# A change to a kernel

A Trainium2 kernel in Tile for eight cores. Each change is traced through the code before it is run; then its result is given, and at the end why.

## The inputs

From the reference program:

~~~python
D_MODEL = 1024
BATCH = 1
SEQ = 512
DEPTH = 2
N_A = DEPTH // 2
N_B = DEPTH - N_A
MIX_W = D_MODEL
MEM_W = D_MODEL
IN_W = MIX_W + MEM_W
POOL_WINDOWS = (2, 4, 8, 16)
N_POOL = len(POOL_WINDOWS)
POOL_C = MIX_W // N_POOL
DIFF_HEADS = 4
DIFF_HD = 128
DIFF_VD = 2 * DIFF_HD
Q_BLOCK = 128
SUBLN_EPS = 1e-5
ROPE_THETA = 500000.0
ROT_DIM = DIFF_HD // 4
N_MEM = 256
MEM_HEADS = 4
MEM_HD = MEM_W // MEM_HEADS
D_FF = ((8 * D_MODEL // 3 + 255) // 256) * 256
NORM_EPS = 1e-6
kernel_name = "yoco_pool_diffattn_memory_block"
_drawn_inputs = setup_float32
def setup_float32(seed: int = 0) -> dict:
    key = jax.random.key(0)
    ks = jax.random.split(key, 24)
    f32 = jnp.float32
    def nrm(k, shape, fan_in):
        return jax.random.normal(k, shape, f32) * (fan_in ** -0.5)
    def gain(k, shape):
        return 1.0 + 0.02 * jax.random.normal(k, shape, f32)
    return {
        "x": jax.random.normal(ks[0], (BATCH, SEQ, D_MODEL), f32),
        "mem": jax.random.normal(ks[1], (BATCH, N_MEM, D_MODEL), f32),
        "w_in": nrm(ks[2], (DEPTH, D_MODEL, IN_W), D_MODEL),
        "w_out": nrm(ks[3], (DEPTH, IN_W, D_MODEL), IN_W),
        "g_mix": gain(ks[4], (DEPTH, D_MODEL)),
        "g_ffn": gain(ks[5], (DEPTH, D_MODEL)),
        "w_gate": nrm(ks[6], (DEPTH, D_MODEL, D_FF), D_MODEL),
        "w_up": nrm(ks[7], (DEPTH, D_MODEL, D_FF), D_MODEL),
        "w_down": nrm(ks[8], (DEPTH, D_FF, D_MODEL), D_FF),
        "g_mem": gain(ks[9], (DEPTH, D_MODEL)),
        "w_mem_kv": nrm(ks[10], (DEPTH, D_MODEL, 2 * MEM_W), D_MODEL),
        "pool_w": nrm(ks[11], (N_A, N_POOL, POOL_C, POOL_C), POOL_C),
        "pool_scale": 1.0 + 0.1 * jax.random.normal(ks[12], (N_A, MIX_W), f32),
        "g_kv": gain(ks[13], (D_MODEL,)),
        "w_kv": nrm(ks[14], (D_MODEL, DIFF_HEADS * 2 * DIFF_HD + DIFF_HEADS * DIFF_VD), D_MODEL),
        "lam_q1": 0.1 * jax.random.normal(ks[15], (N_B, DIFF_HD), f32),
        "lam_k1": 0.1 * jax.random.normal(ks[16], (N_B, DIFF_HD), f32),
        "lam_q2": 0.1 * jax.random.normal(ks[17], (N_B, DIFF_HD), f32),
        "lam_k2": 0.1 * jax.random.normal(ks[18], (N_B, DIFF_HD), f32),
        "g_subln": gain(ks[19], (N_B, DIFF_VD)),
        "g_final": gain(ks[20], (D_MODEL,)),
    }
def setup_float32(seed=0):
    import zlib
    import numpy as np
    out = dict(_drawn_inputs(seed))
    spreads = {}
    factors = {'g_mix': 3.506,
     'g_ffn': 2.816,
     'g_mem': 8.0,
     'g_kv': 4.97,
     'g_subln': 8.0,
     'g_final': 2.945}
    for name, (base, spread) in spreads.items():
        noise = np.random.default_rng([zlib.crc32(name.encode()), seed]).standard_normal(out[name].shape)
        drawn = base * np.exp(spread * noise) if base else spread * noise
        out[name] = __import__('jax').numpy.asarray(drawn.astype(out[name].dtype))
    for name, factor in factors.items():
        out[name] = (out[name] * factor).astype(out[name].dtype)
    return out
def setup_inputs():
    return {k: jnp.asarray(v).astype(jnp.bfloat16) for k, v in setup_float32(0).items()}
~~~

## The kernel

This version passes the check below. Parts that the changes do not touch are left out, as marked.

~~~python
import math
import ml_dtypes
import numpy as np
import concourse.bass as bass
from concourse import mybir
BF = mybir.dt.bfloat16
F32 = mybir.dt.float32
HF = mybir.dt.float16
ACTF = mybir.ActivationFunctionType
OP = mybir.AluOpType
AX = mybir.AxisListType
GROUPS = [list(range(8))]
EIGHT = ("core_a", "core_b", "hbm")
FOUR = ("core_a", "core_b")
NEG = -1.0e30
LAM_INIT = 0.8 - 0.6 * math.exp(-0.3)
FT = ((0, 128), (128, 128), (256, 96))
def input_shard_spec():
    return {
        "w_gate": (None, None, EIGHT),
        "w_up": (None, None, EIGHT),
        "w_down": (None, EIGHT, None),
        "pool_w": (None, FOUR, None, None),
# ... lines 24 to 41 stand in the diff
        g, s = pid // 2, pid % 2
        w = 2 ** (g + 1)
        i = np.arange(128)[:, None]
        t = np.arange(128)[None, :]
        eye = (i == t).astype(np.float32)
        band = ((i <= t) & (i > t - w)).astype(np.float32)
        pd = band / w - eye
        pf = band / np.minimum(t + 1, w) - eye
        po = (i - 128 > t - w).astype(np.float32) / w
        out[pid, :, 0:128] = pf if s == 0 else pd
        out[pid, :, 128:256] = pd
        if s == 1:
            out[pid, 0:16, 256:384] = po[112:128]
# ... lines 55 to 58 left out
def _const_rope():
# ... lines 60 to 64 left out
    for pid in range(8):
        s = pid % 2
        for i, tab in enumerate((cos, sin)):
            full[pid, :, i, 0:512] = tab
            for hf in range(2):
                b = hf * 256 + s * 128
                full[pid, :, i, 512 + hf * 128:640 + hf * 128] = tab[:, b:b + 128]
    return full.astype(np.float16)
def kernel(tc, ins, outs):
    nc = tc.nc
    out = outs[0]
    V, A, P, PE, SP = nc.vector, nc.scalar, nc.gpsimd, nc.tensor, nc.sync
    pid = nc.partition_id()
# ... lines 78 to 83 stand in the diff
    ET = mybir.EngineType
    with tc.sbuf_pool(name="wts", bufs=1) as wp, tc.sbuf_pool(name="work", bufs=2) as kp, tc.psum_pool(
        name="ps", bufs=1
    ) as pp, tc.manual_schedule(engines={ET.PE, ET.Activation, ET.DVE, ET.Pool, ET.SP}):
        st1_cm = tc.sbuf_pool(name="st1", bufs=1)
        sp = st1_cm.__enter__()
        cur = {"pool": wp}
        def W(shape, dt, name):
            return cur["pool"].tile(shape, dt, name=name)
        def S1(shape, dt, name):
            return sp.tile(shape, dt, name=name)
        def mm(shape, name, dt=F32):
            return pp.tile(shape, dt, name=name, tag="mm", bufs=6)
        def hp(shape, name, dt=F32):
            return pp.tile(shape, dt, name=name, tag="hp", bufs=2)
        def gate(dma, after):
            if after is not None:
                tc.add_manual_dep(dma.ins, after.ins.name, SYNC, reason="pace bulk load")
        def kpd(ap):
            return ap.rearrange("(k p) d -> p k d", p=128)
        def bc(ap, n):
            return ap.unsqueeze(2).to_broadcast([ap.shape[0], ap.shape[1], n])
        def cols(t, src, j, after=None):
            gate(SP.dma_start(out=t[:, :, j * 256:(j + 1) * 256], in_=kpd(src[:, bass.ds(grp * 256 + j * 1024, 256)])), after)
        def rows(t, src, j, after=None):
            gate(SP.dma_start(out=t[:, 2 * j:2 * j + 2, :], in_=kpd(src[bass.ds(grp * 256 + j * 1024, 256), :])), after)
        x, mem = ins["x"], ins["mem"]
# ... lines 111 to 118 stand in the diff
            epst[e] = W([128, 1], F32, f"eps{i}")
            V.memset(epst[e][:], e)
        vecs = W([32, 128], BF, "vecs")
        vecs2 = W([28, 128], BF, "vecs2")
        for r0, nm in ((0, "g_mix"), (16, "g_mem")):
            SP.dma_start(out=vecs[r0:r0 + 16, :], in_=ins[nm][:, :].rearrange("l (k p) -> (l k) p", p=128))
        x_raw = S1([128, 2, 1024], BF, "x_raw")
        for t in range(2):
            SP.dma_start(out=x_raw[:, t, :], in_=x[0, bass.ds(par * 128 + t * 256, 128), :])
        w_mkv0 = S1([128, 8, 512], BF, "w_mkv0")
        w_in0 = S1([128, 8, 512], BF, "w_in0")
        cols(w_mkv0, ins["w_mem_kv"][0], 0)
        xh_raw = S1([32, 1024], BF, "xh_raw")
# ... lines 132 to 140 left out
        cc_t = W([128, 768], BF, "cc_t")
        SP.dma_start(out=cc_t[:], in_=d_core[bass.ds(pid, 1), :, :].rearrange("a p f -> (a p) f"))
        w_pool = S1([128, 2, 256], BF, "w_pool")
        SP.dma_start(out=w_pool[:], in_=kpd(ins["pool_w"][0, 0]))
        w_out0 = S1([128, 4, 1024], BF, "w_out0")
        rows(w_out0, ins["w_out"][0], 1)
        rows(w_out0, ins["w_out"][0], 0)
        xo = S1([32, 2, 1024], BF, "xo")
        for q in range(4):
            P.dma_start(out=xo[(q % 2) * 16:(q % 2) * 16 + 16, q // 2, :], in_=x[0, bass.ds(pid * 16 + q * 128, 16), :])
        def ffn_tiles(l):
            return [W([128, 8, 352], BF, f"wg{l}"), W([128, 8, 352], BF, f"wu{l}"), W([128, 3, 1024], BF, f"wd{l}")]
        def load_col(w, i, src, after=None):
            gate(SP.dma_start(out=w[i][:], in_=kpd(src)), after)
        def load_d(w, l, after=None):
            gate(SP.dma_start(out=w[2][:, 0:2, :], in_=kpd(ins["w_down"][l, 0:256, :])), after)
# ... lines 157 to 179 stand in the diff
            def xchg(dst, src, **kw):
                sem = semq.pop(0)
                inc = cc.remote_dma_broadcast_einops(dst, src, remote_sem=sem, **kw)
                cc.wait_inc(sem, inc, acquire=[dst])
            def rstd_of(ss, n, eps, name):
                r = kp.tile([ss.shape[0], 1], F32, name=name)
                A.activation(r[:], ss, ACTF.Ln, bias=epst[eps][0:ss.shape[0], :], scale=1.0 / n)
                A.activation(r[:], r[:], ACTF.Exp, scale=-0.5)
                return r
            def row_ss(raw, rows, name, on_dve):
                sq = kp.tile([rows, 1024], BF, name="sqj" + ("v" if on_dve else "a"), bufs=1)
                ss = kp.tile([rows, 1], F32, name="ss_" + name, bufs=1)
                if on_dve:
                    V.scalar_tensor_tensor(sq[:], raw, 1.0, raw, OP.mult, OP.mult, accum_out=ss[:])
                else:
                    A.activation(sq[:], raw, ACTF.Square, accum_out=ss[:])
                return ss
            def row_scale(raw, r, rows):
                xn = kp.tile([rows, 1024], HF, name="xnj", tag="xnj", bufs=3)
                V.tensor_scalar(xn[:], raw, r[:], None, OP.mult)
                return xn
            def row_tr(xn, rows, name):
                tp = mm([128, 8, rows], name, HF)
                for k in range(8):
                    PE.transpose(tp[:, k, :], xn[:, k * 128:(k + 1) * 128], identh[0:rows, 0:rows])
                return tp
            memT1 = W([128, 8, 256], HF, "memT1")
            memT0 = S1([128, 8, 256], HF, "memT0")
            xT = S1([128, 8, 288], HF, "xT")
            gA = W([128, 32], F32, "gA")
            gB = W([128, 28], F32, "gB")
            G_MIX1, G_MEM0, G_MEM1 = gA[:, 8:16], gA[:, 16:24], gA[:, 24:32]
            G_FFN = (gB[:, 0:8], gB[:, 8:16])
            G_KV = gB[:, 16:24]
            def evac(dst, tp, g, lo, hi, n):
                V.tensor_tensor(dst[:, lo:hi, :], tp[:, lo:hi, :], bc(g[:, lo:hi], n), op=OP.mult)
            def evac_act(dst, tp, g, lo, hi):
                for k in range(lo, hi):
                    A.activation(dst[:, k, :], tp[:, k, :], ACTF.Copy, scale=g[:, k:k + 1])
            ss0 = row_ss(mem_raw[:, 0, :], 128, "m0", False)
            ss1 = row_ss(mem_raw[:, 1, :], 128, "m1", True)
            r0 = rstd_of(ss0[:], 1024.0, 1e-6, "rm0")
# ... lines 222 to 225 left out
            tm0 = row_tr(m0n, 128, "tm0")
            r1 = rstd_of(ss1[:], 1024.0, 1e-6, "rm1")
            m1n = row_scale(mem_raw[:, 1, :], r1, 128)
            tm1 = row_tr(m1n, 128, "tm1")
            sx0 = row_ss(x_raw[:, 0, :], 128, "x0", False)
            evac(memT0[:, :, 0:128], tm0, G_MEM0, 0, 8, 128)
            rx0 = rstd_of(sx0[:], 1024.0, 1e-6, "rx0")
            x0n = row_scale(x_raw[:, 0, :], rx0, 128)
            tx0 = row_tr(x0n, 128, "tx0")
            sx1 = row_ss(x_raw[:, 1, :], 128, "x1", False)
            rx1 = rstd_of(sx1[:], 1024.0, 1e-6, "rx1")
            evac(memT0[:, :, 128:256], tm1, G_MEM0, 0, 5, 128)
# ... lines 238 to 243 stand in the diff
            def mem_kv(mT, w, l):
                km = W([128, 2, 256], HF, f"km{l}")
                vm = W([128, 2, 256], HF, f"vm{l}")
                ps = mm([128, 2, 256], "kvps")
                for dt in range(2):
                    for k in range(8):
                        PE.matmul(ps[:, dt, :], lhsT=w[:, k, dt * 128:(dt + 1) * 128], rhs=mT[:, k, :], start=k == 0, stop=k == 7)
                A.copy(km[:], ps[:])
                yield km, vm
                ps = mm([128, 2, 256], "kvps")
                for mt in range(2):
                    for k in range(8):
                        PE.matmul(ps[:, mt, :], lhsT=mT[:, k, mt * 128:(mt + 1) * 128], rhs=w[:, k, 256:512], start=k == 0, stop=k == 7)
                A.copy(vm[:], ps[:])
                yield km, vm
            g = mem_kv(memT0, w_mkv0, 0)
            km0, vm0 = next(g)
            def softmax(sc, n, name):
                nmx = kp.tile([128, 1], F32, name="nmx_" + name)
                V.tensor_reduce(nmx[:], sc, AX.X, OP.max, negate=True)
                p = kp.tile([128, n], HF, name=f"p_{name}")
                l = kp.tile([128, 1], F32, name="l_" + name)
                A.activation(p[:], sc, ACTF.Exp, bias=nmx[:], accum_out=l[:])
                r = kp.tile([128, 1], F32, name="rl_" + name)
                V.reciprocal(r[:], l[:])
                return p, r
            def mem_attn(qT, km, vm, dst, name):
                sc = mm([128, 256], "msc")
                for dt in range(2):
                    PE.matmul(sc[:], lhsT=qT[:, dt, :], rhs=km[:, dt, :], start=dt == 0, stop=dt == 1)
                p, r = softmax(sc[:], 256, "m" + name)
                V.tensor_scalar(p[:], p[:], r[:], None, OP.mult)
                yield
                tp = mm([128, 2, 128], "mpt", HF)
                for mt in range(2):
                    PE.transpose(tp[:, mt, :], p[:, mt * 128:(mt + 1) * 128], identh[:])
                pT = kp.tile([128, 2, 128], HF, name="mpT")
                V.tensor_copy(pT[:], tp[:])
                yield
                o = mm([128, 2, 128], "mo")
                for dt in range(2):
                    for mt in range(2):
# ... lines 286 to 353 stand in the diff
                hg = hsrc
                if g is not None:
                    hgt = kp.tile([128, 8, 32], F32, name="hg")
                    V.tensor_tensor(hgt[:], hsrc, bc(g, 32), op=OP.mult)
                    hg = hgt[:]
                if keep is not None:
                    V.tensor_copy(keep[:], hsrc)
                yield
                ss = hp([128, 32], "ss")
                for k in range(8):
                    PE.matmul(ss[:], lhsT=ones, rhs=sq[:, k, :], start=k == 0, stop=k == 7)
                r = kp.tile([128, 32], F32, name="nr")
                A.activation(r[:], ss[:], ACTF.Ln, bias=epst[1e-6][:])
                A.activation(r[:], r[:], ACTF.Exp, scale=-0.5)
                xn = kp.tile([128, 16, 8, 2], HF, name="nxn")
                V.tensor_tensor(
                    xn[:].rearrange("p t k q -> p k q t"),
                    hg.rearrange("p k (q t) -> p k q t", q=2),
                    r[:].rearrange("p (q t) -> p q t", q=2).unsqueeze(1).to_broadcast([128, 8, 2, 16]),
                    op=OP.mult,
                )
                xchg(dst[:], xn[:].rearrange("p t k q -> p (t k q)"), repeat="R p c -> S p R c")
                yield
# ... lines 377 to 383 stand in the diff
                    PE.matmul(ps[:, k, :], lhsT=xo[:, h, k * 128:(k + 1) * 128], rhs=ident[0:32, 0:32], start=k == 0, stop=False, skip_group_check=True)
                yield
                for k in range(8):
                    mk["fs", h] = PE.matmul(ps[:, k, :], lhsT=recv0[h][:, k * 128:(k + 1) * 128], rhs=sel4, start=False, stop=k == 7, skip_group_check=True)
                yield from norm_part(ps[:], G_FFN[0], xgf[h], keep=h1[h])
            def mix_sum(h, hold, hn):
                ps = hp([128, 8, 32], "msum")
                for k in range(8):
                    PE.matmul(ps[:, k, :], lhsT=recv1[h][:, k * 128:(k + 1) * 128], rhs=sel4, start=True, stop=True)
                V.tensor_tensor(hn[:], ps[:], hold[:], op=OP.add)
                yield from norm_part(hn[:], G_FFN[1], xgf[h])
            def ffn_sum(h, hold, hn):
                ps = hp([128, 8, 32], "fsum")
                for q in range(2):
                    for k in range(8):
                        PE.matmul(ps[:, k, q * 16:(q + 1) * 16], lhsT=recvf[h][:, q, k * 128:(k + 1) * 128], rhs=sel8, start=True, stop=True)
                V.tensor_tensor(hn[:], ps[:], hold[:], op=OP.add)
                yield from norm_part(hn[:], None, xg1[h])
            def ffn(h, w, split=False):
                wg, wu, wd = w
                act = kp.tile([128, 3, 256], BF, name="act")
                xv = toks(xgf[h])
# ... lines 406 to 418 left out
                send = kp.tile([128, 2, 1024], HF, name="sendf")
                dps = {}
                for q in range(2):
                    for n in range(2):
                        dps[q, n] = mm([128, 512], "dps")
                for i, (f0, fs) in enumerate(FT):
                    for q in range(2):
                        for n in range(2):
                            last = PE.matmul(dps[q, n][:], lhsT=act[0:fs, i, q * 128:(q + 1) * 128], rhs=wd[0:fs, i, n * 512:(n + 1) * 512], start=i == 0, stop=i == 2, skip_group_check=True)
                    if i == 1 and split:
                        yield last
                for q in range(2):
                    for n in range(2):
# ... lines 432 to 450 stand in the diff
            w_kv = W([128, 8, 512], BF, "w_kv")
            w_in1 = W([128, 8, 512], BF, "w_in1")
            w_out1 = W([128, 4, 1024], BF, "w_out1")
            ffn1 = ffn_tiles(1)
            kT = W([128, 2, 512], HF, "kT")
# ... lines 456 to 468 stand in the diff
            cols(w_kv, ins["w_kv"], 1, m0)
# ... lines 470 to 476 stand in the diff
            m2 = next(fa)
            cols(w_in1, ins["w_in"][1], 1, m2)
            cols(w_in1, ins["w_in"][1], 0, m2)
# ... lines 480 to 487 stand in the diff
            V.tensor_reduce(lams[:], prod[:], AX.X, OP.add)
            A.activation(lams[:], lams[:], ACTF.Exp)
# ... lines 490 to 504 stand in the diff
                rps = mm([32, 2, n], "rps")
                for c in range(2):
                    PE.matmul(rps[:, c, :], lhsT=perm, rhs=dst[:, c, :], start=True, stop=True)
                cosb = rope[:, 0, col:col + n].unsqueeze(1).to_broadcast([32, 2, n])
                sinb = rope[:, 1, col:col + n].unsqueeze(1).to_broadcast([32, 2, n])
                t1 = kp.tile([32, 2, n], HF, name="rt1" + name)
                t2 = kp.tile([32, 2, n], HF, name="rt2" + name)
                V.tensor_tensor(t1[:], dst[0:32], cosb, op=OP.mult)
                V.tensor_tensor(t2[:], rps[:], sinb, op=OP.mult)
                V.tensor_tensor(dst[0:32], t1[:], t2[:], op=OP.add)
            def mixer1(h):
                xv = toks(xg1[h])
                b = h * 256
                n = b + 256
                nk = n // 128
                mixT = kp.tile([128, 4, 128], HF, name="mixT")
                qd = kp.tile([128, 2, 128], HF, name="qd")
                qm = kp.tile([128, 2, 128], HF, name="qm")
                kps = mm([128, 2, 256], "kps")
                for c in range(2):
# ... lines 525 to 646 stand in the diff
~~~

## The check

Each version is built for the chip and then run in the instruction-level simulator with its race detector on. The run must end, and the outputs must be finite and agree with the reference within bounds. A version can fail by a data race, a semaphore race, a deadlock, NaN or inf, wrong values, a read of memory that it has not written, or a refusal by the build. The simulator fills memory that was never written with NaN and refuses most reads of bytes that still belong to an earlier tile. Tile gives a tile its slot at its first write; tiles of one tag take their slots in the order in which the code first writes them, while other ready work may be reordered; a deadlock over slots is found when the kernel is built. The race detector takes semaphore waits and drains, with what follows from them, as order. Queue order serves between TensorE's matmuls and transposes, except in the row-tile case below; on another engine it does not order a compute instruction's write after an earlier compute instruction's read, whatever the distance. It also counts as data races, when nothing orders them, two engines on one PSUM bank and 32-partition quadrant, reads included; two matmuls from different row tiles of one tiling mode into one bank and quadrant; and two Pool instructions in which different Q7 cores both read or both write the same 16 partitions, the cores being counted from each operand's start partition. A wait on an engine's compute instruction covers its earlier compute instructions. Most reads of SBUF or PSUM bytes last written under another tensor's name are refused, padding included.

## Change 1, to the kernel above

~~~diff
--- before.py
+++ after.py
@@ -24,18 +24,23 @@
         "pool_scale": (None, FOUR),
     }
 def _const_shared():
-    c = np.zeros((128, 128 + 32 + 32 + 32 + 128 + 32), np.float32)
+    c = np.zeros((128, 128 + 32 + 16 + 128 + 32 + 8 * 128), np.float32)
     c[:, 0:128] = np.eye(128)
+    c[:, 176:304] = 1.0 / 1024.0
+    for j in range(16):
+        c[j + 16, 304 + j] = -1.0
+        c[j, 304 + 16 + j] = 1.0
     for r in range(8):
         for p in range(16):
             c[r * 16 + p, 128 + (r % 2) * 16 + p] = 1.0
             c[r * 16 + p, 160 + p] = 1.0
-            c[r * 16 + p, 192 + 16 + p] = 1.0
-    c[:, 224:352] = 1.0 / 1024.0
-    for j in range(16):
-        c[j + 16, 352 + j] = -1.0
-        c[j, 352 + 16 + j] = 1.0
+            for ch in range(4):
+                for q in range(2):
+                    c[r * 16 + p, 336 + (ch * 2 + q) * 128 + ch * 32 + q * 16 + p] = 1.0
     return c.astype(ml_dtypes.bfloat16)
+def _const_quad():
+    i = np.arange(128)
+    return (((i[:, None] % 32) == (i[None, :] % 32)) / 1024.0).astype(np.float32)
 def _const_core():
     out = np.zeros((8, 128, 768), np.float32)
     for pid in range(8):
@@ -78,6 +83,7 @@
     grp = pid // 2
     par = pid % 2
     d_shared = nc.inline_tensor(_const_shared(), name="c_shared")
+    d_quad = nc.inline_tensor(_const_quad(), name="c_quad")
     d_core = nc.inline_tensor(_const_core(), name="c_core")
     d_rope = nc.inline_tensor(_const_rope(), name="c_rope")
     SYNC = mybir.DependencyInfo(mybir.DependencyClass.Sync, mybir.DependencyReason.DATA)
@@ -111,8 +117,8 @@
         mem_raw = S1([128, 2, 1024], BF, "mem_raw")
         for t in range(2):
             A.dma_start(out=mem_raw[:, t, :], in_=mem[0, t * 128:(t + 1) * 128, :])
-        cs = W([128, 384], BF, "cs")
-        A.dma_start(out=cs[:], in_=d_shared[:, :])
+        cs = W([128, 1360], BF, "cs")
+        A.dma_start(out=cs[:, 0:336], in_=d_shared[:, 0:336])
         A.preload_act_table_set("natural_log_exp_and_others")
         epst = {}
         for i, e in enumerate((1e-6, 1e-5)):
@@ -157,23 +163,24 @@
             gate(SP.dma_start(out=w[2][0:96, 2, :], in_=ins["w_down"][l, 256:352, :]), after)
         w_mkv1 = W([128, 8, 512], BF, "w_mkv1")
         cols(w_mkv1, ins["w_mem_kv"][1], 0)
-        cols(w_mkv1, ins["w_mem_kv"][1], 1)
         ffn0 = ffn_tiles(0)
         load_col(ffn0, 0, ins["w_gate"][0])
+        load_col(ffn0, 1, ins["w_up"][0])
         ident = cs[:, 0:128]
         identh = W([128, 128], HF, "identh")
         V.tensor_copy(identh[:], ident)
         sel4 = cs[:, 128:160]
         sel8 = cs[:, 160:176]
-        selq = [cs[:, 160:192], cs[:, 192:224]]
-        ones = cs[:, 224:352]
-        perm = cs[:, 352:384]
+        ones = cs[:, 176:304]
+        perm = cs[:, 304:336]
+        selp = [cs[:, 336 + i * 128:464 + i * 128] for i in range(8)]
+        quad = W([128, 128], F32, "quad")
         recv0 = [W([128, 1024], HF, f"recv0{h}") for h in range(2)]
         recvf = [W([128, 2, 1024], HF, f"recvf{h}") for h in range(2)]
         recv1 = [W([128, 1024], HF, f"recv1{h}") for h in range(2)]
         xgf = [W([128, 8, 256], HF, f"xgf{h}") for h in range(2)]
         xg1 = [W([128, 8, 256], HF, f"xg1{h}") for h in range(2)]
-        fin_g = [W([128, 2, 1024], BF, f"fin_g{h}") for h in range(2)]
+        fin_g = [W([128, 8, 256], BF, f"fin_g{h}") for h in range(2)]
         bufs = [t[:] for t in recv0 + recvf + recv1 + xgf + xg1 + fin_g]
         with tc.collective(replica_groups=GROUPS, shared_outs=bufs, sems=16) as cc:
             semq = list(cc.sems)
@@ -238,6 +245,8 @@
             evac_act(memT0[:, :, 128:256], tm1, G_MEM0, 5, 8)
             x1n = row_scale(x_raw[:, 1, :], rx1, 128)
             tx1 = row_tr(x1n, 128, "tx1")
+            ssh = row_ss(xh_raw[:], 32, "xh", False)
+            rh = rstd_of(ssh[:], 1024.0, 1e-6, "rh")
             evac(xT[:, :, 0:128], tx0, gA[:, 0:8], 0, 8, 128)
             evac(xT[:, :, 128:256], tx1, gA[:, 0:8], 0, 5, 128)
             evac_act(xT[:, :, 128:256], tx1, gA[:, 0:8], 5, 8)
@@ -286,68 +295,92 @@
                         PE.matmul(o[:, dt, :], lhsT=vm[:, mt, dt * 128:(dt + 1) * 128], rhs=pT[:, mt, :], start=mt == 0, stop=mt == 1)
                 A.copy(dst, o[:])
                 yield
-            q0 = S1([128, 2, 256], HF, "q0")
-            qps = mm([128, 2, 256], "qps")
-            for dt in range(2):
-                for k in range(8):
-                    PE.matmul(qps[:, dt, :], lhsT=w_in0[:, k, 256 + dt * 128:384 + dt * 128], rhs=xT[:, k, 0:256], start=k == 0, stop=k == 7)
-            V.tensor_scalar(q0[:], qps[:], 0.0625, None, OP.mult)
-            ssh = row_ss(xh_raw[:], 32, "xh", False)
-            rh = rstd_of(ssh[:], 1024.0, 1e-6, "rh")
-            xhn = row_scale(xh_raw[:], rh, 32)
+            def out_proj(mixT, w, dst):
+                send = kp.tile([128, 1024], HF, name="send1")
+                ps = [mm([128, 512], "ops") for _ in range(2)]
+                def part(kts, first):
+                    for n in range(2):
+                        for i, kt in enumerate(kts):
+                            mk["ops"] = PE.matmul(ps[n][:], lhsT=mixT[:, kt, :], rhs=w[:, kt, n * 512:(n + 1) * 512], start=first and i == 0, stop=not first and i == 1, skip_group_check=True)
+                part((2, 3), True)
+                yield
+                part((0, 1), False)
+                V.tensor_copy(send[:, 0:512], ps[0][:])
+                A.copy(send[:, 512:1024], ps[1][:])
+                xchg(dst[:], send[:], rearrange="R (S p) f -> S (R p) f")
+                yield
+            mk = {}
             mix0 = S1([128, 4, 256], HF, "mix0")
             u = S1([128, 2, 256], HF, "u")
-            ups = mm([128, 2, 256], "ups")
+            uh = S1([32, 256], HF, "uh")
+            def q_tile(t):
+                ps = mm([128, 2, 128], "qps")
+                for dt in range(2):
+                    for k in range(8):
+                        PE.matmul(ps[:, dt, :], lhsT=w_in0[:, k, 256 + dt * 128:384 + dt * 128], rhs=xT[:, k, t * 128:(t + 1) * 128], start=k == 0, stop=k == 7)
+                q = S1([128, 2, 128], HF, f"q0{t}")
+                A.activation(q[:], ps[:], ACTF.Copy, scale=0.0625)
+                return q
             def u_tile(t):
+                ps = mm([128, 256], "ups")
                 for k in range(8):
-                    PE.matmul(ups[:, t, :], lhsT=xT[:, k, t * 128:(t + 1) * 128], rhs=w_in0[:, k, 0:256], start=k == 0, stop=k == 7)
-            u_tile(0)
-            th_ = row_tr(xhn, 32, "txh")
-            ma = [mem_attn(q0[:, :, t * 128:(t + 1) * 128], km0, vm0, mix0[:, 2:4, t * 128:(t + 1) * 128], f"0{t}") for t in range(2)]
-            for m in ma:
-                next(m)
-            u_tile(1)
-            evac(xT[:, :, 256:288], th_, gA[:, 0:8], 0, 8, 32)
-            A.copy(u[:], ups[:])
+                    PE.matmul(ps[:], lhsT=xT[:, k, t * 128:(t + 1) * 128], rhs=w_in0[:, k, 0:256], start=k == 0, stop=k == 7)
+                A.copy(u[:, t, :], ps[:])
+            def pool_tile(t):
+                pl = kp.tile([128, 2, 128], HF, name="pl")
+                ps = mm([128, 2, 128], "plps")
+                for ct in range(2):
+                    c0 = ct * 128
+                    PE.matmul(ps[:, ct, :], lhsT=u[:, t, c0:c0 + 128], rhs=cc_t[:, t * 128:(t + 1) * 128], start=True, stop=False)
+                    PE.matmul(ps[:, ct, :], lhsT=uh[:, c0:c0 + 128], rhs=cc_t[0:32, 256 + t * 128:384 + t * 128], start=False, stop=True)
+                V.tensor_copy(pl[:], ps[:])
+                return pl
+            def pool_out(t, pl):
+                ps = mm([128, 2, 128], "yps")
+                for et in range(2):
+                    for ct in range(2):
+                        PE.matmul(ps[:, et, :], lhsT=w_pool[:, ct, et * 128:(et + 1) * 128], rhs=pl[:, ct, :], start=ct == 0, stop=ct == 1)
+                sl = slice(t * 128, (t + 1) * 128)
+                A.activation(mix0[:, 0, sl], ps[:, 0, :], ACTF.Copy, scale=gB[:, 24:25])
+                V.tensor_scalar(mix0[:, 1, sl], ps[:, 1, :], gB[:, 25:26], None, OP.mult)
+            def mattn0(t, q):
+                return mem_attn(q[:], km0, vm0, mix0[:, 2:4, t * 128:(t + 1) * 128], f"0{t}")
+            q00 = q_tile(0)
+            xhn = row_scale(xh_raw[:], rh, 32)
+            txh = row_tr(xhn, 32, "txh")
             evac(memT1[:, :, 0:128], tm0, G_MEM1, 0, 8, 128)
-            uh = S1([32, 256], HF, "uh")
+            evac(xT[:, :, 256:288], txh, gA[:, 0:8], 0, 8, 32)
+            next(g)
+            evac(memT1[:, :, 128:256], tm1, G_MEM1, 0, 8, 128)
+            ma0 = mattn0(0, q00)
+            next(ma0)
             uhps = mm([32, 256], "uhps")
             for k in range(8):
                 PE.matmul(uhps[:], lhsT=xT[:, k, 256:288], rhs=w_in0[:, k, 0:256], start=k == 0, stop=k == 7)
             A.copy(uh[:], uhps[:])
             vt2 = hp([128, 28], "vt2", BF)
             PE.transpose(vt2[:], vecs2[:], ident[0:28, 0:28])
-            for m in ma:
-                next(m)
             V.tensor_copy(gB[:], vt2[:])
+            u_tile(0)
+            next(ma0)
+            q01 = q_tile(1)
+            pl0 = pool_tile(0)
+            next(ma0)
+            pool_out(0, pl0)
+            po0 = out_proj(mix0[:, :, 0:128], w_out0, recv0[0])
+            next(po0)
+            next(po0)
+            ma1 = mattn0(1, q01)
+            next(ma1)
+            u_tile(1)
+            g = mem_kv(memT1, w_mkv1, 1)
             next(g)
-            pl = S1([128, 2, 256], HF, "pl")
-            plps = mm([128, 2, 256], "plps")
-            for ct in range(2):
-                c0 = ct * 128
-                for t in range(2):
-                    o = plps[:, ct, t * 128:(t + 1) * 128]
-                    PE.matmul(o, lhsT=u[:, t, c0:c0 + 128], rhs=cc_t[:, t * 128:(t + 1) * 128], start=True, stop=False)
-                    PE.matmul(o, lhsT=uh[:, c0:c0 + 128], rhs=cc_t[0:32, 256 + t * 128:384 + t * 128], start=False, stop=True)
-            V.tensor_copy(pl[:], plps[:])
-            for m in ma:
-                next(m)
-            yps = mm([128, 2, 256], "yps")
-            for et in range(2):
-                for ct in range(2):
-                    PE.matmul(yps[:, et, :], lhsT=w_pool[:, ct, et * 128:(et + 1) * 128], rhs=pl[:, ct, :], start=ct == 0, stop=ct == 1)
-            A.activation(mix0[:, 0, :], yps[:, 0, :], ACTF.Copy, scale=gB[:, 24:25])
-            V.tensor_scalar(mix0[:, 1, :], yps[:, 1, :], gB[:, 25:26], None, OP.mult)
-            def out_proj(mixT, w, dst, src_name):
-                send = kp.tile([128, 1024], HF, name=src_name, tag="send1")
-                for n in range(2):
-                    ps = mm([128, 512], "ops")
-                    for i, kt in enumerate((2, 3, 0, 1)):
-                        PE.matmul(ps[:], lhsT=mixT[:, kt, :], rhs=w[:, kt, n * 512:(n + 1) * 512], start=i == 0, stop=i == 3)
-                    (V.tensor_copy if n == 0 else A.copy)(send[:, n * 512:(n + 1) * 512], ps[:])
-                xchg(dst[:], send[:], rearrange="R (S p) f -> S (R p) f")
-            for t in range(2):
-                out_proj(mix0[:, :, t * 128:(t + 1) * 128], w_out0, recv0[t], "send0")
+            next(ma1)
+            pl1 = pool_tile(1)
+            next(ma1)
+            pool_out(1, pl1)
+            po1 = out_proj(mix0[:, :, 128:256], w_out0, recv0[1])
+            next(po1)
             def norm_part(hsrc, g, dst, keep=None):
                 sq = kp.tile([128, 8, 32], BF, name="nsq")
                 A.activation(sq[:], hsrc, ACTF.Square)
@@ -377,7 +410,6 @@
             def toks(xg):
                 return xg[:].rearrange("p r c -> p (r c)").rearrange("p (t k q) -> p k q t", k=8, q=2)
             h1 = [W([128, 8, 32], F32, f"h1{h}") for h in range(2)]
-            mk = {}
             def first_sum(h):
                 ps = hp([128, 8, 32], "fs0")
                 for k in range(8):
@@ -432,19 +464,17 @@
                         (V.tensor_copy if n == 0 else A.copy)(send[:, q, n * 512:(n + 1) * 512], dps[q, n][:])
                 xchg(recvf[h][:], send[:], rearrange="R (S p) q f -> S (R p) q f")
                 yield last
-            evac_act(memT1[:, :, 128:256], tm1, G_MEM1, 0, 4)
-            evac(memT1[:, :, 128:256], tm1, G_MEM1, 4, 8, 128)
             f0, f1 = first_sum(0), first_sum(1)
             next(f0)
-            next(f1)
-            g = mem_kv(memT1, w_mkv1, 1)
+            next(f0)
+            cols(w_mkv1, ins["w_mem_kv"][1], 1, mk["fs", 0])
+            SP.dma_start(out=cs[:, 336:1360], in_=d_shared[:, 336:1360])
+            SP.dma_start(out=quad[:], in_=d_quad[:, :])
+            next(po1)
             next(f0)
             next(f1)
-            load_col(ffn0, 1, ins["w_up"][0], mk["fs", 0])
-            next(f0)
-            next(g)
             next(f1)
-            km1, vm1 = next(g)
+            next(f1)
             st1_cm.__exit__(None, None, None)
             late_cm = tc.sbuf_pool(name="late", bufs=1, reuse_waits="tile")
             cur["pool"] = late_cm.__enter__()
@@ -456,13 +486,13 @@
             v1 = W([128, 4, 256], HF, "v1")
             rope = W([32, 2, 768], HF, "rope")
             lamv = W([128, 4, 128], BF, "lamv")
-            gfin = W([32, 1024], BF, "gfin")
+            gfin = W([128, 256], BF, "gfin")
             h2 = [W([128, 8, 32], F32, f"h2{h}") for h in range(2)]
             h3 = [W([128, 8, 32], F32, f"h3{h}") for h in range(2)]
             nlam = W([128, 1], F32, "nlam")
             lams = W([128, 2], F32, "lams")
             gsub = W([128, 2], F32, "gsub")
-            fa, fb = ffn(0, ffn0), ffn(1, ffn0)
+            fa, fb = ffn(0, ffn0), ffn(1, ffn0, split=True)
             m0 = next(fa)
             load_d(ffn0, 0, m0)
             cols(w_kv, ins["w_kv"], 0, m0)
@@ -470,7 +500,8 @@
             SP.dma_start(out=rope[:], in_=d_rope[bass.ds(pid, 1), :, :, :].rearrange("a p i t -> (a p) i t"))
             for j, nm in enumerate(("lam_q1", "lam_k1", "lam_q2", "lam_k2")):
                 SP.dma_start(out=lamv[:, j, :], in_=ins[nm][0:1, :].to_broadcast([128, 128]))
-            SP.dma_start(out=gfin[:], in_=ins["g_final"][:].unsqueeze(0).to_broadcast([32, 1024]))
+            for c in range(4):
+                SP.dma_start(out=gfin[c * 32:(c + 1) * 32, :], in_=ins["g_final"][c * 256:(c + 1) * 256].unsqueeze(0).to_broadcast([32, 256]))
             next(fa)
             next(fa)
             next(fb)
@@ -480,8 +511,20 @@
             w_kvh = w_kv[:].bitcast(HF)
             w_inh = w_in1[:].bitcast(HF)
             next(fb)
+            sa = ffn_sum(0, h1[0], h2[0])
+            for k in range(4):
+                V.tensor_scalar(w_kvh[:, k, :], w_kv[:, k, :], G_KV[:, k:k + 1], None, OP.mult)
+            next(sa)
+            next(fb)
+            for k in range(4, 8):
+                V.tensor_scalar(w_kvh[:, k, :], w_kv[:, k, :], G_KV[:, k:k + 1], None, OP.mult)
+            next(sa)
+            next(fb)
+            m3 = next(fb)
+            rows(w_out1, ins["w_out"][1], 1, m3)
+            rows(w_out1, ins["w_out"][1], 0, m3)
             for k in range(8):
-                V.tensor_scalar(w_kvh[:, k, :], w_kv[:, k, :], G_KV[:, k:k + 1], None, OP.mult)
+                V.tensor_scalar(w_inh[:, k, :], w_in1[:, k, :], G_MIX1[:, k:k + 1], None, OP.mult)
             prod = kp.tile([128, 2, 128], F32, name="prod", tag="hg")
             for j in range(2):
                 V.tensor_tensor(prod[:, j, :], lamv[:, 2 * j, :], lamv[:, 2 * j + 1, :], op=OP.mult)
@@ -490,15 +533,7 @@
             V.tensor_tensor(nlam[:], lams[:, 1:2], lams[:, 0:1], op=OP.subtract)
             V.tensor_scalar(nlam[:], nlam[:], float(-LAM_INIT), None, OP.add)
             V.tensor_scalar(gsub[:], gB[:, 26:28], float(1.0 - LAM_INIT), None, OP.mult)
-            next(fb)
-            sa = ffn_sum(0, h1[0], h2[0])
-            next(sa)
-            m3 = next(fb)
-            next(sa)
-            rows(w_out1, ins["w_out"][1], 1, m3)
-            rows(w_out1, ins["w_out"][1], 0, m3)
-            for k in range(8):
-                V.tensor_scalar(w_inh[:, k, :], w_in1[:, k, :], G_MIX1[:, k:k + 1], None, OP.mult)
+            km1, vm1 = next(g)
             sb = ffn_sum(1, h1[1], h2[1])
             mask = cc_t[:, 512:768]
             def rope_apply(dst, n, col, name):
@@ -525,122 +560,155 @@
                     for k in range(8):
                         PE.matmul(kps[:, c, :], lhsT=w_kvh[:, k, c * 128:(c + 1) * 128], rhs=xv[:, k], start=k == 0, stop=k == 7)
                 A.copy(kT[:, :, b:n], kps[:])
-                yield
+                yield "K"
                 qps_ = mm([128, 4, 128], "qps1")
-                for m in (2, 3, 0, 1):
-                    for k in range(8):
-                        mk["q", h] = PE.matmul(qps_[:, m, :], lhsT=w_inh[:, k, m * 128:(m + 1) * 128], rhs=xv[:, k, bass.ds(par, 1), :], start=k == 0, stop=k == 7)
-                V.tensor_scalar(qm[:], qps_[:, 2:4, :], 0.0625, None, OP.mult)
-                A.activation(qd[:], qps_[:, 0:2, :], ACTF.Copy, scale=float(128 ** -0.5))
+                def qmm(ms):
+                    for m in ms:
+                        for k in range(8):
+                            mk["q", h] = PE.matmul(qps_[:, m, :], lhsT=w_inh[:, k, m * 128:(m + 1) * 128], rhs=xv[:, k, bass.ds(par, 1), :], start=k == 0, stop=k == 7)
+                qmm((2, 3))
+                A.activation(qm[:], qps_[:, 2:4, :], ACTF.Copy, scale=0.0625)
                 rope_apply(kT[:, :, b:n], 256, b, "k")
-                yield
+                yield "Qm"
+                qmm((0, 1))
+                V.tensor_scalar(qd[:], qps_[:, 0:2, :], float(128 ** -0.5), None, OP.mult)
+                ma = mem_attn(qm[:], km1, vm1, mixT[:, 2:4, :], "1")
+                yield "Qd"
                 vps = mm([128, 2, 256], "vps")
                 def vmm(q):
                     for k in range(8):
                         PE.matmul(vps[:, q, :], lhsT=xv[:, k, q, :], rhs=w_kvh[:, k, 256:512], start=k == 0, stop=k == 7)
                 vmm(0)
                 rope_apply(qd[:], 128, 512 + h * 128, "q")
-                ma = mem_attn(qm[:], km1, vm1, mixT[:, 2:4, :], "1")
                 next(ma)
-                yield
+                yield "V0"
                 vmm(1)
                 A.copy(v1[:, 2 * h:2 * h + 2, :], vps[:])
-                yield
-                scs = []
+                yield "V1"
+                scs, nm, p, l = [], [], [], []
                 for c in range(2):
                     sc = mm([128, 512], "dsc")
                     PE.matmul(sc[:, 0:n], lhsT=qd[:, c, :], rhs=kT[:, c, 0:n], start=True, stop=False, skip_group_check=True)
                     PE.matmul(sc[:, b:n], lhsT=ident, rhs=mask, start=False, stop=True, skip_group_check=True)
-                    scs.append(sc)
-                (p0, r0), (p1, r1) = [softmax(scs[c][:, 0:n], n, f"d{c}{h}") for c in range(2)]
-                V.tensor_scalar(r1[:], r1[:], nlam[:], None, OP.mult)
-                V.tensor_scalar(p0[:], p0[:], r0[:], None, OP.mult)
-                V.scalar_tensor_tensor(p0[:], p1[:], r1[:], p0[:], OP.mult, OP.add)
+                    scs.append(sc[:, 0:n])
+                for c in range(2):
+                    t = kp.tile([128, 1], F32, name=f"nmxd{c}")
+                    V.tensor_reduce(t[:], scs[c], AX.X, OP.max, negate=True)
+                    nm.append(t)
+                for c in range(2):
+                    pc = kp.tile([128, n], HF, name=f"pd{c}{h}", bufs=1)
+                    lc = kp.tile([128, 1], F32, name=f"ld{c}")
+                    A.activation(pc[:], scs[c], ACTF.Exp, bias=nm[c][:], accum_out=lc[:])
+                    p.append(pc)
+                    l.append(lc)
+                r = [kp.tile([128, 1], F32, name=f"rd{c}") for c in range(2)]
+                V.reciprocal(r[0][:], l[0][:])
+                V.reciprocal(r[1][:], l[1][:])
+                cf = kp.tile([128, 1], F32, name="cf")
+                V.scalar_tensor_tensor(cf[:], r[1][:], nlam[:], l[0][:], OP.mult, OP.mult)
+                V.scalar_tensor_tensor(p[0][:], p[1][:], cf[:], p[0][:], OP.mult, OP.add)
+                yield "sc"
                 next(ma)
-                yield
+                yield "mpt"
                 tp = mm([128, 4, 128], "dpt", HF)
                 for kt in range(nk):
-                    PE.transpose(tp[:, kt, :], p0[:, kt * 128:(kt + 1) * 128], identh[:])
+                    PE.transpose(tp[:, kt, :], p[0][:, kt * 128:(kt + 1) * 128], identh[:])
                 aT = kp.tile([128, 4, 128], HF, name="aT")
                 V.tensor_copy(aT[:, 0:nk], tp[:, 0:nk])
                 next(ma)
-                yield
+                yield "dpt"
                 o = mm([128, 256], "dops")
                 for kt in range(nk):
                     PE.matmul(o[:], lhsT=aT[:, kt, :], rhs=v1[:, kt, :], start=kt == 0, stop=kt == nk - 1)
                 osq = kp.tile([128, 256], BF, name="osq")
                 oss = kp.tile([128, 1], F32, name="oss")
-                A.activation(osq[:], o[:], ACTF.Square, accum_out=oss[:])
+                A.activation(osq[:], o[:], ACTF.Square, scale=r[0][:], accum_out=oss[:])
                 rs = rstd_of(oss[:], 256.0, 1e-5, "ors")
                 on = kp.tile([128, 256], HF, name="on")
-                V.tensor_scalar(on[:], o[:], rs[:], None, OP.mult)
-                yield
+                V.tensor_scalar(on[:], o[:], r[0][:], rs[:], OP.mult, OP.mult)
+                yield "dops"
+                po = out_proj(mixT, w_out1, recv1[h])
+                next(po)
+                yield "pre"
                 tp2 = mm([128, 2, 128], "dot", HF)
                 for dt in range(2):
                     PE.transpose(tp2[:, dt, :], on[:, dt * 128:(dt + 1) * 128], identh[:])
                 A.activation(mixT[:, 0, :], tp2[:, 0, :], ACTF.Copy, scale=gsub[:, 0:1])
                 V.tensor_scalar(mixT[:, 1, :], tp2[:, 1, :], gsub[:, 1:2], None, OP.mult)
-                out_proj(mixT, w_out1, recv1[h], "send1")
-                yield
+                yield "dot"
+                next(po)
+                yield "ops"
+            def run(gen, upto):
+                while next(gen) != upto:
+                    pass
             a, b = mixer1(0), mixer1(1)
+            run(a, "K")
             next(sb)
-            next(a)
+            run(a, "Qm")
             next(sb)
-            next(a)
+            run(a, "sc")
             load_col(ffn1, 0, ins["w_gate"][1], mk["q", 0])
             load_col(ffn1, 1, ins["w_up"][1], mk["q", 0])
             load_d(ffn1, 1, mk["q", 0])
-            next(a)
-            next(a)
-            next(a)
-            next(b)
-            next(a)
-            next(b)
-            next(a)
-            next(b)
-            next(a)
-            next(b)
-            next(b)
+            run(b, "K")
+            run(a, "dpt")
+            run(b, "Qm")
+            run(a, "pre")
+            run(b, "Qd")
+            run(a, "ops")
+            run(b, "V1")
+            run(b, "sc")
             sa = mix_sum(0, h2[0], h3[0])
+            run(b, "mpt")
             next(sa)
-            next(b)
+            run(b, "dpt")
             next(sa)
-            next(b)
-            next(b)
-            fa, fb = ffn(0, ffn1), ffn(1, ffn1, split=True)
+            run(b, "pre")
+            fa, fb = ffn(0, ffn1, split=True), ffn(1, ffn1, split=True)
+            next(fa)
+            run(b, "ops")
+            next(fa)
+            next(fa)
             sb = mix_sum(1, h2[1], h3[1])
-            next(fa)
+            next(sb)
             next(fa)
             next(sb)
             next(fa)
-            next(sb)
-            next(fb)
-            next(fa)
+            next(fb)
+            next(fb)
             next(fb)
             next(fb)
             def final(h):
-                hb = kp.tile([128, 8, 32], BF, name="hb")
-                V.tensor_copy(hb[:], h3[h][:])
-                fs = [hp([32, 512], "fin") for _ in range(2)]
-                ss = kp.tile([32, 2], F32, name="fss")
-                junk = kp.tile([32, 512], BF, name="fjunk")
-                for n in range(2):
-                    for k in range(4):
-                        PE.matmul(fs[n][:, k * 128:(k + 1) * 128], lhsT=hb[:, n * 4 + k, :], rhs=ident, start=k == 0, stop=False, skip_group_check=True)
+                hz = kp.tile([128, 8, 128], BF, name="hz")
+                V.memset(hz[:], 0.0)
+                for c in range(4):
+                    V.tensor_copy(hz[:, 2 * c:2 * c + 2, c * 32:(c + 1) * 32], h3[h][:, 2 * c:2 * c + 2, :])
+                fs = hp([128, 256], "fin")
+                for k in range(8):
+                    PE.matmul(fs[:, (k % 2) * 128:(k % 2) * 128 + 128], lhsT=hz[:, k, :], rhs=ident, start=k == 0, stop=False, skip_group_check=True)
+                yield
+                for q in range(2):
+                    for c in range(4):
+                        PE.matmul(fs[:], lhsT=selp[c * 2 + q], rhs=recvf[h][:, q, c * 256:(c + 1) * 256], start=False, stop=q == 1 and c == 3, skip_group_check=True)
+                junk = kp.tile([128, 256], BF, name="osq")
+                ss = kp.tile([128, 1], F32, name="fss")
+                A.activation(junk[:], fs[:], ACTF.Square, accum_out=ss[:])
+                sp_ = mm([128, 1], "fsp")
+                PE.matmul(sp_[:], lhsT=quad[:], rhs=ss[:], start=True, stop=True)
+                r = rstd_of(sp_[:], 1.0, 1e-6, "fr")
+                fo = kp.tile([128, 256], BF, name="fo")
+                V.scalar_tensor_tensor(fo[:], fs[:], r[:], gfin[:], OP.mult, OP.mult)
+                xchg(fin_g[h][:], fo[:], repeat="R p c -> S p R c")
+                ov = out[0, h * 256:(h + 1) * 256, :].rearrange("(q r p) (c f) -> c q p r f", q=2, p=16, c=4)
+                for c in range(4):
                     for q in range(2):
-                        PE.matmul(fs[n][:], lhsT=selq[q], rhs=recvf[h][:, q, n * 512:(n + 1) * 512], start=False, stop=q == 1, skip_group_check=True)
-                    A.activation(junk[:], fs[n][:], ACTF.Square, accum_out=ss[:, n:n + 1])
-                st = kp.tile([32, 1], F32, name="fst")
-                V.tensor_tensor(st[:], ss[:, 0:1], ss[:, 1:2], op=OP.add)
-                r = rstd_of(st[:], 1024.0, 1e-6, "fr")
-                fo = kp.tile([32, 1024], BF, name="fo", tag="xnj", bufs=3)
-                for n in range(2):
-                    sl = slice(n * 512, (n + 1) * 512)
-                    V.scalar_tensor_tensor(fo[:, sl], fs[n][:], r[:], gfin[:, sl], OP.mult, OP.mult)
-                xchg(fin_g[h][:], fo[:], repeat="R (q p) c -> S (R p) q c", sizes={"q": 2})
-                SP.dma_start(out=out[0, h * 256:(h + 1) * 256, :].rearrange("(q p) d -> p q d", p=128), in_=fin_g[h][:])
-            next(fb)
-            final(0)
-            next(fb)
-            final(1)
+                        i = c * 32 + q * 16
+                        (SP if q == 0 else A).dma_start(out=ov[c, q], in_=fin_g[h][i:i + 16, :, :])
+                yield
+            e0, e1 = final(0), final(1)
+            next(e0)
+            next(e1)
+            next(fb)
+            next(e0)
+            next(e1)
             late_cm.__exit__(None, None, None)
~~~

### Trace

1. Hunks in order.
- `_const_shared`: width 128+32+16+128+32+1024 = 1360; `selq` columns go, eight 128-column selectors come. `_const_quad` is new, with `d_quad`.
- `cs` grows to 1360 columns, and the early DMA fills 0:336.
- Preamble: `ones`, `perm`, `selp` re-sliced; new `quad`; `fin_g` becomes [128,8,256]. The second half of `w_mkv1` moves later, `w_up` earlier.
- `ssh`/`rh` move up.
- Layer-0 mixer: split per token tile; `out_proj` becomes a two-step generator; tag "mm" is reused.
- `first_sum` order, late loads of `cs[:, 336:1360]` and `quad`.
- `gfin` [128,256]; `ffn(1, ffn0, split=True)`; weight scaling interleaved; `km1, vm1 = next(g)` later.
- `mixer1`: labelled yields, normalisation deferred; `run` drives it.
- `final`: a generator on [128,256], new exchange layout, eight output DMAs per half.

2. Do the constants match the slices? Eye 0:128, sel4 128:160, sel8 160:176, ones 176:304, perm 304:336. Perm writes 304+j and 320+j, j<16, so it ends at 335. `selp[7]` is 1232:1360, matching `336 + (ch*2+q)*128`. The early DMA covers every slice read before `final`; the rest is written by `SP.dma_start(out=cs[:, 336:1360], ...)` before the `selp` reads. `quad` is likewise written under its own name. Closed.

3. `w_mkv1`: the first `next(g)` of layer 1 reads `w[:, k, 0:256]`, filled by `cols(w_mkv1, ..., 0)`. Columns 256:512 are read at `km1, vm1 = next(g)`, after `cols(w_mkv1, ..., 1, mk["fs", 0])`. That key is set in the second `next(f0)`, just before. `vm0` is filled by the second `next(g)` of layer 0, before `ma0` uses it in its third step. Closed.

4. Generator counts. `first_sum` yields three times: f0 gets 2+1, f1 gets 3. `po0` gets 2; `po1` gets 1, then 1 after f0's second step. `ma0` and `ma1` get 3 each. The old calls show `ffn` yielding 4 times, 5 with split. Layer 0: fa 4; fb one early, one in context, two around `sa`, then `m3`: 5. Layer 1: fa 1+2+1+1 = 5; fb 4, then 1 after e0/e1: 5. Each `ffn_sum` and `mix_sum` gets 2. The labels for `run` occur in the order asked: a takes K, Qm, sc, dpt, pre, ops; b takes K, Qm, Qd, V1, sc, mpt, dpt, pre, ops. No StopIteration.

5. Can the six "mm" slots jam? Early: tm0, tm1, tx0, tx1, kvps, qps make six. The seventh, txh, takes a slot such as tx0's, whose `evac` is already issued on VectorE. tm0 and tm1 are freed by the `memT1` evacs before msc. Every later tile is consumed in its own step, except the two `ops` of `po1`; only hp tiles are allocated between its steps.
In `mixer1`, b holds `qps_` from Qm while a runs through dops (1) and takes two `ops`: at most 4, then a's rps-free steps follow; b's `run(b, "Qd")` ends `qps_`. From b's "pre", two `ops` stand while `next(fa)` runs; the gate/up tiles are in left-out lines, but the later dot tile adds only one. The four `dps` stand only over hp steps (`next(sb)`, `next(e0)`, `next(e1)`). No printed line exceeds six.

6. "hp", two slots: `fs0` and `ss` are retired inside their steps; f0 finishes before f1 starts. The two `fin` tiles take both slots only after `mix_sum(1)`'s `ss` has been read. Closed.

7. Cross-core order. `next(f0)` makes PE wait for recv0[0] before `po1` sends recv0[1]; every core issued `po0`'s exchange earlier, so no circle. `next(sa)` waits for recvf[0], sent by the fourth `next(fa)` on all cores. Exchanges: recv0, xgf, recvf, xg1, recv1, xgf, recvf, fin_g, two each = 16, equal to `sems=16`.
Could a reused buffer be overwritten early? The second xgf[h] send follows recv1[h] from every core, hence its earlier FFN reads. The second recvf[h] send follows that xgf[h], issued after `ffn_sum` read it. Closed.

8. Is st1 released too soon? `next(po1)` reads `mix0` and `w_out0`, and f1 reads `xo`; both precede `st1_cm.__exit__`. Later steps name no S1 tile. Closed.

9. PSUM in `out_proj`: kt=2 starts, kt=3, 0, 1 add, and kt=1 stops; separate tiles, so no other start clears their bits.
`qps_` is 4×128×4 = 2048 bytes, one bank. ScalarE reads `qps_[:, 2:4, :]`, then `qmm((0, 1))` starts again in that bank. The Trainium skill's PSUM page says `first_mm` clears bits, not data, and that a TensorE write beside a read in one bank and quadrant collides. Does anything order them? Tile serialises any same-bank pair of two engines within a tensor, so the second `qmm` waits for the read, and VectorE's `qd` waits for the matmuls. The groups 2 and 3 are complete by then. Closed.

10. Deferred softmax. Before: p0·r0 + p1·r1·nlam. Now `cf` = r1·nlam·l0, so p0 + p1·cf equals the old value times l0. `Square` with `scale=r[0][:]` and the two-scalar `tensor_scalar` restore r0. Both scalars are fp32. l lies between 1 and 512, so cf stays well inside fp16. `pd{c}{h}` with one buffer is used once per name. Same result within rounding.

11. `final`, first part. `hz` is zeroed, then columns c*32:(c+1)*32 of k=2c, 2c+1 are filled; same-engine order is Tile's. k=0 starts on columns 0:128 and clears the bank's bits; k=1 on 128:256 without start overwrites, as the PSUM page states for clear bits; k=2..7 add, with zeros off their own quadrant. Row c*32+j gets features c*256..c*256+255. `selp[c*2+q]` puts the sum over r of row r*16+p at c*32+q*16+p, the same row as token j = q*16+p. All eight write all 256 columns, adding zeros elsewhere. Correct.

12. `quad` sums partitions equal mod 32, divided by 1024, giving the mean square of each token on all four of its rows. fp32 lhsT and rhs, one column, PSUM output; `rstd_of(sp_[:], 1.0, ...)` reads PSUM on ScalarE, legal. `fo` takes one PSUM tensor and SBUF `gfin`, whose row block c holds g_final[c*256:...]. `osq` has the same shape and dtype as in `mixer1`.

13. Exchange and output. `repeat="R p c -> S p R c"` from [128,256] to [128,8,256] is the `norm_part` form. `ov[c, q]` is [16, 8, 256] in p, r, f, with token q*128+r*16+p; `fin_g[h][i:i+16]` with i = c*32+q*16 matches, and `xo` was loaded by `pid * 16 + q * 128`. Both SP and ScalarE queues read `fin_g`; `cc.wait_inc(..., acquire=[dst])` is the recorded producer for both. ScalarE blocking on fin_g[0] before e1's `Square` makes no cycle, since every core issues e0's exchange first.

14. Space: wp +1952+512; late −1536; st1 −1024; kp roughly even (hz +4096, pl and fo +1024 each; pd −3072, fjunk −2048, hb −1024). About 1–1.5 KiB net; the total cannot be formed.

15. Weighing. No fault was found. The riskiest new access is the second `qmm` in the bank ScalarE reads, closed by Tile's same-bank serialisation; next are the two-queue read of `fin_g` and the slot count through the left-out part of `ffn`. The forecast is a pass.

Verdict before the run: it passes the check (chance of passing: 81 in 100).

### Result

The version passed the check.

## Why change 1 passed

A near version deadlocked:

~~~text
concourse.bass_interp.DeadlockException: Deadlock detected!
Tile fsp_1591 (needed by I-1592, InstMatmult from kernel.py::697) is waiting for a slot of tag 'hp' of pool 'ps' (bufs=2); all of that tag's slots are held by fin_1546, fin_1561.
If the tiles on a line above must be live at the same time, raise bufs= for their tag or give some of them another tag.
Core 0, ins I-1594, InstActivation from kernel.py::193 deadlocked waiting for instruction I-1592, InstMatmult from kernel.py::697 to complete in instruction I-1594
Core 0, ins I-1595, InstActivation from kernel.py::194 deadlocked waiting for instruction I-1594, InstActivation from kernel.py::193 to complete in instruction I-1595
[cut]
~~~

From that version to this one:

~~~diff
--- before.py
+++ after.py
@@ -694,5 +694,5 @@
                 ss = kp.tile([128, 1], F32, name="fss")
                 A.activation(junk[:], fs[:], ACTF.Square, accum_out=ss[:])
-                sp_ = hp([128, 1], "fsp")
+                sp_ = mm([128, 1], "fsp")
                 PE.matmul(sp_[:], lhsT=quad[:], rhs=ss[:], start=True, stop=True)
                 r = rstd_of(sp_[:], 1.0, 1e-6, "fr")
~~~

The change makes `final` a generator and runs both halves' first parts, `next(e0)` then `next(e1)`, before either is finished. Each takes `fs = hp([128, 256], "fin")`, written there by the `hz` matmuls. Tag "hp" has `bufs=2`, so both slots are then held. The first `fs` stays live until the `scalar_tensor_tensor` into `fo`, and that needs `r`, which needs the small sum tile.

The line that keeps this right is `sp_ = mm([128, 1], "fsp")`. It takes that tile from tag "mm" with six buffers. In each half it is allocated after the FFN generators have been advanced past their last sums, so a slot comes free.

The near version has `sp_ = hp([128, 1], "fsp")`, the only differing line. Its message says tile `fsp_1591` waits for a slot of 'hp', "all of that tag's slots are held by fin_1546, fin_1561": the two `fin` tiles. The stuck matmul is the `quad` one. Two activations follow it in a chain, likely the `Ln` and `Exp` of `rstd_of`. The rule comes from the message: tiles that must be live together need separate slots of their tag. The build finds the cycle, so no program results.

On a chip. No chip run of this version is shown, and a pass in the simulator leaves that open.

The trace in hindsight. The forecast was right. Step 6 decided the `hp` count but ended at "both slots only after `mix_sum(1)`'s `ss` has been read. Closed"; it did not say that `fsp` must stay out of "hp". Step 12 named the matmul's legality and not its tag.
Step 6 is false in "retired inside their steps" for `fs0`: it is written in the first step of `first_sum` and last read in the second, which does no harm because no other "hp" tile is written between them. Step 5 likewise leaves out that the two `ops` of `po0` cross a yield, again with no other tile written between.
Step 7 holds: TensorE reads recv0[0] before `po1` sends recv0[1], every core issued `po0`'s exchange earlier, and 8 pairs give 16 semaphores.
Step 13 holds too: `wait_inc` itself executes nothing and holds no engine, but the output DMAs that read `fin_g[0]` wait for the count on their issuing queues. One of those queues is ScalarE's, so e1's `Square` stands behind that wait.
Step 5 rested on left-out `ffn` lines, and step 14 formed no total. The pass settles slots, space and races for the simulator.

To carry over. When a change keeps two generators open across a yield, count the PSUM tiles of each tag that both hold, and check that every tile needed to finish the first one comes from a tag with a free slot.
